# A change to a kernel

A Trainium2 kernel in Tile. Each change is traced through the code before it is run; then its result is given, and at the end why.

## The inputs

From the reference program:

~~~python
D_MODEL = 2048
BATCH = 1
SEQ = 256
DEPTH = 2
HEAD_DIM = 128
CHUNK = 128
QB = 128
N_A_GROUPS = 8
A_WIDTH = N_A_GROUPS * HEAD_DIM
N_B_HEADS = 8
DILATED_CONFIGS = ((128, 1), (512, 4), (2048, 16))
N_B_GROUPS = len(DILATED_CONFIGS)
B_WIDTH = N_B_HEADS * HEAD_DIM
MIX_WIDTH = A_WIDTH + B_WIDTH
IN_WIDTH = 2 * A_WIDTH + N_B_GROUPS * B_WIDTH + 2 * B_WIDTH
D_FF = -(-8 * D_MODEL // (3 * 256)) * 256
ROPE_THETA = 10000.0
EPS = 1e-6
kernel_name = "hybrid_gmlp_dilated_attn_block"
_drawn_inputs = setup_inputs
def setup_inputs(seed: int = 0) -> dict:
    key = jax.random.key(seed)
    ks = jax.random.split(key, 17)
    f32 = jnp.float32
    nrm = lambda k, shape, scale: jax.random.normal(k, shape, f32) * scale
    gain = lambda k, shape: 1.0 + 0.02 * jax.random.normal(k, shape, f32)
    return {
        "x": jax.random.normal(ks[0], (BATCH, SEQ, D_MODEL), f32),
        "mix_norm": gain(ks[1], (DEPTH, D_MODEL)),
        "w_in": nrm(ks[2], (DEPTH, D_MODEL, IN_WIDTH), D_MODEL ** -0.5),
        "a_ln_g": gain(ks[3], (DEPTH, N_A_GROUPS, HEAD_DIM)),
        "a_ln_b": nrm(ks[4], (DEPTH, N_A_GROUPS, HEAD_DIM), 0.02),
        "a_w_s": nrm(ks[5], (DEPTH, N_A_GROUPS, CHUNK, CHUNK), CHUNK ** -0.5),
        "a_b_s": gain(ks[6], (DEPTH, N_A_GROUPS, CHUNK)),
        "q_norm": gain(ks[7], (DEPTH, HEAD_DIM)),
        "k_norm": gain(ks[8], (DEPTH, HEAD_DIM)),
        "a_out_norm": gain(ks[9], (DEPTH, A_WIDTH)),
        "b_out_norm": gain(ks[10], (DEPTH, B_WIDTH)),
        "w_out": nrm(ks[11], (DEPTH, MIX_WIDTH, D_MODEL), MIX_WIDTH ** -0.5),
        "ffn_norm": gain(ks[12], (DEPTH, D_MODEL)),
        "w_gate": nrm(ks[13], (DEPTH, D_MODEL, D_FF), D_MODEL ** -0.5),
        "w_up": nrm(ks[14], (DEPTH, D_MODEL, D_FF), D_MODEL ** -0.5),
        "w_down": nrm(ks[15], (DEPTH, D_FF, D_MODEL), D_FF ** -0.5),
    }
def setup_inputs(seed=0):
    import zlib
    import numpy as np
    out = dict(_drawn_inputs(seed))
    spreads = {}
    factors = {'a_ln_g': 7.763,
     'a_ln_b': 7.719,
     'a_b_s': 4.954,
     'q_norm': 5.402,
     'k_norm': 5.722,
     'a_out_norm': 3.857,
     'b_out_norm': 3.748,
     'ffn_norm': 3.88}
    for name, (base, spread) in spreads.items():
        noise = np.random.default_rng([zlib.crc32(name.encode()), seed]).standard_normal(out[name].shape)
        drawn = base * np.exp(spread * noise) if base else spread * noise
        out[name] = __import__('jax').numpy.asarray(drawn.astype(out[name].dtype))
    for name, factor in factors.items():
        out[name] = (out[name] * factor).astype(out[name].dtype)
    return out
~~~

## The kernel

This version passes the check below. Parts that the changes do not touch are left out, as marked.

~~~python
from contextlib import ExitStack
import concourse.bass as bass
import concourse.tile as tile
from concourse import mybir
from concourse._compat import with_exitstack
from concourse.masks import make_identity
F32 = mybir.dt.float32
F32R = mybir.dt.float32r
BF16 = mybir.dt.bfloat16
ACTF = mybir.ActivationFunctionType
ALU = mybir.AluOpType
P = 128
D = 2048
SEQ = 256
NT = SEQ // P
DEPTH = 2
KD = D // P
NG = 8
NH = 8
HH = 4
W = 512
D_FF = 5632
NFF = D_FF // W
KFF = D_FF // P
A_WIDTH = 1024
DIL = ((128, 1), (512, 4), (2048, 16))
NQ = len(DIL)
EPS = 1e-6
BIG = 1e30
KC = 4
HK = 2
S_GU = 4
FORMS = ("11", "22", "S1", "S3", "S2", "12", "S4")
SLOTS = 22
PLAIN_RAW, PLAIN_RING = 3, 4
UNIT_RAW, UNIT_RING = 5, 6
CHUNKS = ((4, 4), (4, 4), (3, 2))
MM_NS = 227
FFN_LIMIT = 30000
H_NS = 4000
MARGIN_NS = 800
BACKLOG_NS = 4000
UNIT_NS = 3000
UNITS = 3
WARM = 9
X_NS = 3000
START_NS = 6000
class Queues:
    def __init__(self):
        self.pe = 0.0
        self.at = {"act": 0.0, "dve": 0.0, "pool": 0.0}
        self.chain = 0.0
    def spend(self, engine, ns):
        start = max(self.at[engine], self.chain, self.pe)
        self.at[engine] = start + ns
        self.chain = start + ns + 90
    def spend_pe(self, ns):
        self.pe = max(self.pe, self.chain) + ns
        self.chain = self.pe + 90
    def backlog(self):
        return max(self.at["act"], self.at["dve"]) - self.pe
class Engine:
    def __init__(self, queues, engine, name, cost):
        self._q, self._e, self._name, self._cost = queues, engine, name, cost
    def __getattr__(self, op):
        f = getattr(self._e, op)
        def call(**kw):
            n = 1
            for d in kw["out"].shape[1:]:
                n *= d
            self._q.spend(self._name, self._cost(op, n, kw))
            return f(**kw)
        return call
def act_cost(op, n, kw):
    return 150 + 0.84 * n + (0 if isinstance(kw.get("scale", 1.0), float) else 90)
def dve_cost(op, n, kw):
    if op == "bn_stats":
        n = 128
    return 120 + n * (0.52 if op == "tensor_scalar" else 1.05)
def pool_cost(op, n, kw):
    return 1000
class Lease:
    def __init__(self, q, n):
        self.q, self.free = q, [0.0] * n
    def can(self, n):
        return sum(f <= self.q.pe for f in self.free) >= n
    def take(self, n=1):
        if not self.can(n):
            yield lambda: self.can(n)
        self.free.sort()
        del self.free[:n]
    def give(self, n=1):
        self.free += [self.q.chain] * n
class Raw:
    def __init__(self, srcs, cap):
        self.srcs, self.cap, self.tile = srcs, cap, None
class Item:
    def __init__(self, slots, cap, prep, run):
        self.slots, self.cap, self.prep, self.run = slots, cap, prep, run
@with_exitstack
def trunk_kernel(ctx: ExitStack, tc: tile.TileContext, aps: dict):
    nc = tc.nc
    PSUM = bass.MemoryType.PSUM
    q = Queues()
    act = Engine(q, nc.scalar, "act", act_cost)
    dve = Engine(q, nc.vector, "dve", dve_cost)
    pool = Engine(q, nc.gpsimd, "pool", pool_cost)
# ... lines 108 to 113 left out
    const = ctx.enter_context(tc.tile_pool(name="const", bufs=1))
    gen = ctx.enter_context(tc.tile_pool(name="gen", bufs=SLOTS))
    tmp = ctx.enter_context(tc.tile_pool(name="tmp", bufs=2))
    st_p = ctx.enter_context(tc.tile_pool(name="st_p", bufs=32))
    mm_p = ctx.enter_context(tc.tile_pool(name="mm_p", bufs=4, space=PSUM))
    sc_p = ctx.enter_context(tc.tile_pool(name="sc_p", bufs=1, space=PSUM))
    sd_p = ctx.enter_context(tc.tile_pool(name="sd_p", bufs=2, space=PSUM))
    def slot(shape, dtype, name):
        return gen.tile(list(shape), dtype, tag="g", name=name)
    def t2(name, shape=(P, W), dtype=F32):
        return tmp.tile(list(shape), dtype, tag="t2", name=name)
    def stat(name, shape):
        return st_p.tile(list(shape), F32, tag="st", name=name)
    def side(name, shape=(P, 2, SEQ)):
        return sd_p.tile(list(shape), F32, tag="sd", name=name)
    ident = const.tile([P, P], F32, name="ident")
    mhalf = const.tile([P, 16], F32, name="mhalf")
    junk = const.tile([P, W], BF16, name="junk")
    masks = const.tile([P, NQ, P + SEQ], BF16, name="masks")
    mixg = const.tile([P, DEPTH, KD], F32, name="mixg")
    ffng = const.tile([P, DEPTH, KD], F32, name="ffng")
    aog = const.tile([P, DEPTH, NG], F32, name="aog")
    bog = const.tile([P, DEPTH, NH], F32, name="bog")
    bs = const.tile([P, DEPTH, NG], F32, name="bs")
    xs = [const.tile([P, D], F32, name=f"xs{t}") for t in range(NT)]
    def rsqrt(out, in_, scale, n):
        flat = 1
        for d in n:
            flat *= d
        s = stat("rsq", [P, *n])
        e = mhalf[:, :flat]
        if len(n) == 2:
            e = e.rearrange("p (a b) -> p a b", a=n[0])
        dve.tensor_scalar(out=s, in0=in_, scalar1=scale, scalar2=EPS, op0=ALU.mult, op1=ALU.add)
        pool.tensor_tensor(out=out, in0=s, in1=e, op=ALU.pow)
    def pause(ns):
        q.chain = max(q.chain, q.pe) + ns
        yield
    class Job:
        def __init__(self, steps, limit):
            self.steps = steps
            self.limit = limit
            self.t = q.pe
            self.when = None
        def step(self):
            saved, q.chain = q.chain, self.t
            try:
                self.when = next(self.steps)
            except StopIteration:
                jobs.remove(self)
            self.t, q.chain = q.chain, saved
    jobs = []
    def add(steps, limit=BACKLOG_NS):
        jobs.append(Job(steps, limit))
        jobs.sort(key=lambda job: -job.limit)
    def run_jobs(extra=0):
        for job in list(jobs):
            if job.t + MARGIN_NS <= q.pe and (job.when is None or job.when()):
                if q.backlog() <= job.limit + extra:
                    job.step()
    def drain(ready):
        stuck = 0
        while not ready():
            assert stuck < 2000, "operand is never made"
            stuck += 1
            q.pe += 100
            run_jobs(1000)
    def split_scaled(hi, lo, src, g):
        act.activation(out=hi, in_=src, func=ACTF.Copy, scale=g)
        dve.scalar_tensor_tensor(
            out=lo, in0=src, scalar=g, in1=hi.bitcast(F32), op0=ALU.mult, op1=ALU.subtract)
    def transpose_pair(src_of, c0, name):
        tp = side(name)
        for i in range(2):
            for t in range(NT):
                q.spend_pe(108)
                nc.tensor.transpose(
                    out=tp[:, i, t * P:(t + 1) * P], in_=src_of(t)[:, (c0 + i) * P:(c0 + i + 1) * P],
                    identity=ident)
        return tp
    def quad_T(src_of, put, g_of, name, free=lambda: None):
        yield from sd_lease.take(2)
        both = slot([P, 2, 4, SEQ], F32R, name)
        hi, lo = both[:, 0], both[:, 1]
        tps = [transpose_pair(src_of, 2 * pr, name + "p") for pr in range(2)]
        free()
        yield
        for pr in range(2):
            tp = tps[pr]
            if g_of is None:
                sl = slice(2 * pr, 2 * pr + 2)
                act.activation(out=hi[:, sl, :], in_=tp, func=ACTF.Copy)
                dve.tensor_tensor(
                    out=lo[:, sl, :], in0=tp, in1=hi[:, sl, :].bitcast(F32), op=ALU.subtract)
            else:
                for i in range(2):
                    k = 2 * pr + i
                    split_scaled(hi[:, k, :], lo[:, k, :], tp[:, i, :], g_of(k))
            sd_lease.give()
            if pr == 0:
                yield
        put(hi, lo)
    class Layer:
        pass
    layers = [Layer() for _ in range(DEPTH)]
    for l, L in enumerate(layers):
        L.l = l
        L.xT = {}
        L.fT = {}
        L.aT = {}
        L.bT = {}
        L.hT = {}
        L.kv = {}
        L.kvt = {}
        L.tab_ready = False
    def operand(table):
        def get(kt, t):
            drain(lambda: kt // 4 in table)
            hi, lo = table[kt // 4]
            sl = slice(t * P, (t + 1) * P)
            return hi[:, kt % 4, sl], lo[:, kt % 4, sl]
        return get
    def row_scale(ssq, n, width, name):
        r = const.tile([P, NT], F32, name=name)
        s = stat("rs", [P, NT])
        dve.tensor_reduce(out=s, in_=ssq, axis=mybir.AxisListType.X, op=ALU.add)
        rsqrt(r, s, 1.0 / width, (NT,))
        return r
    def layer_consts(L):
        l = L.l
        yield from pause(9000)
        yield from t2_lease.take(2)
        tabs = slot([P, 2, 4 * SEQ], F32, "tab")
        L.tab = tabs[:, 0, :].rearrange("p (a b t d) -> p a b t d", a=2, b=2, t=NT)
        cs = tabs[:, 1, :2 * NT * P].rearrange("p (j t d) -> p j t d", j=2, t=NT)
        nc.sync.dma_start(out=cs, in_=aps["cs"])
        g = [t2("gn", (P, 2, P)) for _ in range(2)]
        for i, nm in enumerate(("k_norm", "q_norm")):
            nc.sync.dma_start(out=g[i], in_=aps[nm][l].partition_broadcast(P))
        yield from pause(6000)
        for i in range(2):
            for j in range(2):
                for t in range(NT):
                    dve.scalar_tensor_tensor(
                        out=L.tab[:, j, i, t, :], in0=cs[:, j, t, :],
                        scalar=1.0 if i == 0 else -(P ** -0.5), in1=g[i][:, j, :],
                        op0=ALU.mult, op1=ALU.mult)
            t2_lease.give()
            yield
        L.tab_ready = True
        yield from pause(50000)
        ln = slot([P, 2, A_WIDTH], F32, "ln")
        L.lng, L.lnb = ln[:, 0, :], ln[:, 1, :]
        L.wsT = tabs[:, 1, :].rearrange("p (g d) -> p g d", g=NG)
        nc.sync.dma_start(out=L.lng, in_=aps["a_ln_g"][l].partition_broadcast(P))
        nc.sync.dma_start(out=L.lnb, in_=aps["a_ln_b"][l].partition_broadcast(P))
        nc.sync.dma_start(out=L.wsT, in_=aps["a_w_s"][l])
        yield from pause(9000)
        pool.affine_select(
            out=L.wsT, in_=L.wsT, pattern=[[0, NG], [1, P]], compare_op=ALU.is_ge, fill=0.0,
            base=0, channel_multiplier=-1)
    def qk_done(L, pair, first):
        def job(Z):
# ... lines 277 to 304 left out
            for t in range(NT):
                pn = pns[t]
                o = rot[:, NT + t, :].rearrange("p (h d) -> p h d", h=HH)
                A, B = (L.tab[:, j, 0 if first else 1:2, t, :] for j in range(2))
                hf = P // 2
                def each(tab):
                    n = tab.shape[2]
                    return tab.unsqueeze(2).to_broadcast([P, tab.shape[1], HH // tab.shape[1], n])
                def heads(a):
                    return a.rearrange("p (c h) d -> p c h d", c=A.shape[1])
# ... lines 315 to 340 left out
        def job(Z):
            vb = slot([P, 2, NT, W], F32, "vb")
            v, b_out = vb[:, 0], vb[:, 1]
            for t in range(NT):
                act.activation(out=v[:, t, :], in_=Z[t], func=ACTF.Copy, scale=L.r[:, t:t + 1])
            mm_lease.give(2)
            left = [HH * NT]
            for pair in (2 * half, 2 * half + 1):
                yield lambda: all((pair, w) in L.kv for w in ("k", 0, 1, 2))
                for h in range(2):
                    for t in range(NT):
                        yield from unit_lease.take()
                        yield from sc_lease.take()
                        add(attn_unit(L, pair, h, t, v, b_out, left), UNIT_NS)
                        yield
            yield lambda: not left[0]
            for t in range(NT):
                act.activation(
                    out=junk, in_=b_out[:, t, :], func=ACTF.Square,
                    accum_out=L.bss[:, t, half:half + 1])
            yield
            if half == 1:
                L.r_b = row_scale(L.bss, 2, 1024, f"rb{L.l}")
            yield from quad_T(
                lambda t: b_out[:, t, :], lambda hi, lo: L.bT.__setitem__(half, (hi, lo)),
                lambda k: bog[:, L.l, half * HH + k:half * HH + k + 1], "bT")
        return job
    def attn_unit(L, pair, h, t, v, b_out, left):
# ... lines 369 to 375 left out
        sc = sc_p.tile([P, 2 * W], F32, tag="sc", name="sc")
# ... lines 377 to 419 left out
    def gv_done(L, blk):
        def job(Z):
            yield from t2_lease.take(2)
            if blk == 0:
                L.vh = slot([P, 2, NT, HH, P], F32, "vh")
            vh = L.vh[:, blk]
            vg = []
            for t in range(NT):
                a = t2("vg")
                act.activation(out=a, in_=Z[t], func=ACTF.Gelu, scale=L.r[:, t:t + 1])
                vg.append(a)
            mm_lease.give(2)
            yield
            mv = stat("mv", [P, NT, HH, 2])
            for t in range(NT):
                for g in range(HH):
                    bst = stat("bst", [P, 6])
                    dve.bn_stats(out=bst, in_=vg[t][:, g * P:(g + 1) * P])
                    dve.bn_aggr(out=mv[:, t, g, :], in_=bst)
                yield
            rstd = stat("rstd", [P, NT, HH])
            rsqrt(rstd, mv[:, :, :, 1], 1.0, (NT, HH))
            yield
            for t in range(NT):
                for g in range(HH):
                    dve.tensor_scalar(
                        out=vh[:, t, g, :], in0=vg[t][:, g * P:(g + 1) * P],
                        scalar1=mv[:, t, g, 0:1], scalar2=rstd[:, t, g:g + 1],
                        op0=ALU.subtract, op1=ALU.mult)
                t2_lease.give()
                yield
                flat = vh[:, t, :, :].rearrange("p h d -> p (h d)")
                sl = slice(blk * W, (blk + 1) * W)
                dve.tensor_tensor(out=flat, in0=flat, in1=L.lng[:, sl], op=ALU.mult)
                dve.tensor_tensor(out=flat, in0=flat, in1=L.lnb[:, sl], op=ALU.add)
                yield
            L.kv["vh", blk] = vh
        return job
    def gu_done(L, blk):
        def job(Z):
            uo = slot([P, 2, NT, HH, P], F32, "uo")
            ug, ao = uo[:, 0], uo[:, 1]
            for t in range(NT):
                act.activation(
                    out=ug[:, t, :, :].rearrange("p h d -> p (h d)"), in_=Z[t], func=ACTF.Gelu,
                    scale=L.r[:, t:t + 1])
            mm_lease.give(2)
            yield lambda: ("vh", blk) in L.kv
            vh = L.kv["vh", blk]
            yield from sd_lease.take(2)
            gts = [side("gt", (P, 2, NT, P)) for pr in range(2)]
            for g in range(HH):
                q.spend_pe(427)
                nc.tensor.matmul(
                    out=gts[g // 2][:, g % 2, :, :], lhsT=L.wsT[:, blk * HH + g, :],
                    rhs=vh[:, :, g, :], start=True, stop=True)
            yield
            for g in range(HH):
                dve.scalar_tensor_tensor(
                    out=ao[:, :, g, :], in0=gts[g // 2][:, g % 2, :, :],
                    scalar=bs[:, L.l, blk * HH + g:blk * HH + g + 1], in1=ug[:, :, g, :],
                    op0=ALU.add, op1=ALU.mult)
                if g % 2:
                    sd_lease.give()
            yield
            rows = [ao[:, t, :, :].rearrange("p h d -> p (h d)") for t in range(NT)]
            for t in range(NT):
                act.activation(
                    out=junk, in_=rows[t], func=ACTF.Square, accum_out=L.ass[:, t, blk:blk + 1])
            yield from quad_T(
                lambda t: rows[t], lambda hi, lo: L.aT.__setitem__(blk, (hi, lo)),
                lambda k: aog[:, L.l, blk * HH + k:blk * HH + k + 1], "aT")
            if blk == 1:
                L.r_a = row_scale(L.ass, 2, 1024, f"ra{L.l}")
        return job
    class Forms:
        def __init__(self, halves, s):
            self.halves, self.s, self.ready = halves, s, set()
        def at(self, f):
            h = self.halves[FORMS.index(f)]
            return h[:, 0, :self.s, :], h[:, 1, :self.s, :]
        def get(self, f, k):
            drain(lambda: f in self.ready)
            hi, lo = self.at(f)
            return hi[:, k, :], lo[:, k, :]
    def form_halves(n, name):
        tiles = [slot([P, 2, 2, 4, P], F32R, name) for _ in range(n // 2)]
        return [t[:, h] for t in tiles for h in range(2)]
    def raw_T(src_of, dst, g_of, name, free=lambda: None):
        yield from sd_lease.take(2)
        tps = [transpose_pair(src_of, 2 * pr, name) for pr in range(2)]
        free()
        yield
        for pr in range(2):
            if g_of is None:
                act.activation(out=dst[:, 2 * pr:2 * pr + 2, :], in_=tps[pr], func=ACTF.Copy)
            else:
                for i in range(2):
                    k = 2 * pr + i
                    act.activation(
                        out=dst[:, k, :], in_=tps[pr][:, i, :], func=ACTF.Copy, scale=g_of(k))
            sd_lease.give()
            yield
    def make_forms(F, xg):
        def quarter(t, h):
            return xg[:, h, :F.s, t * P:(t + 1) * P]
        a11, a12, a21, a22 = quarter(0, 0), quarter(0, 1), quarter(1, 0), quarter(1, 1)
        def split(f, src):
            hi, lo = F.at(f)
            act.activation(out=hi, in_=src, func=ACTF.Copy)
            dve.tensor_tensor(out=lo, in0=src, in1=hi.bitcast(F32), op=ALU.subtract)
            F.ready.add(f)
        split("11", a11)
        split("22", a22)
        dve.tensor_tensor(out=a22, in0=a21, in1=a22, op=ALU.add)
        dve.tensor_tensor(out=a21, in0=a11, in1=a21, op=ALU.subtract)
        yield
        split("S1", a22)
        split("12", a12)
        dve.tensor_tensor(out=a11, in0=a22, in1=a11, op=ALU.subtract)
        dve.tensor_tensor(out=a12, in0=a12, in1=a11, op=ALU.subtract)
        yield
        split("S2", a11)
        split("S3", a21)
        split("S4", a12)
    def x_columns(j, ssq, put, g_of, scale_done):
        cols = slice(j * W, (j + 1) * W)
        for t in range(NT):
            act.activation(
                out=junk, in_=xs[t][:, cols], func=ACTF.Square, accum_out=ssq[:, t, j:j + 1])
        yield from put(j, lambda t: xs[t][:, cols], lambda k: g_of(4 * j + k))
        if j == D // W - 1:
            scale_done()
    def put_plain(table, name):
        def put(j, src_of, g_of):
            yield from quad_T(src_of, lambda hi, lo: table.__setitem__(j, (hi, lo)), g_of, name)
        return put
    def put_f(L):
        plain = put_plain(L.fT, "fT")
        def put(j, src_of, g_of):
            if j >= 2:
                yield from plain(j, src_of, g_of)
                return
            if j == 0:
                L.xg = slot([P, 2, 4, SEQ], F32, "xg")
            yield from raw_T(src_of, L.xg[:, j], g_of, "fTp")
            if j == 1:
                L.f_halves = form_halves(8, "fF")
                L.fF = Forms(L.f_halves, S_GU)
                yield from make_forms(L.fF, L.xg)
        return put
    def wout_done(L, j, part):
        def job(Z):
            yield lambda: hasattr(L, "r_" + part)
            cols = slice(j * W, (j + 1) * W)
            r = L.r_a if part == "a" else L.r_b
            for t in range(NT):
                dve.scalar_tensor_tensor(
                    out=xs[t][:, cols], in0=Z[t], scalar=r[:, t:t + 1], in1=xs[t][:, cols],
                    op0=ALU.mult, op1=ALU.add)
            mm_lease.give(2)
            yield
            if part == "a":
                def scale_done():
                    L.r2 = row_scale(L.fss, 4, D, f"r2{L.l}")
                yield from x_columns(j, L.fss, put_f(L), lambda k: ffng[:, L.l, k:k + 1], scale_done)
        return job
    class Chunk:
        def __init__(self, L, j0, n, s):
            self.L, self.j0, self.n, self.s = L, j0, n, s
            self.table, self.F, self.xg = {}, None, None
        def put_h(self, j, src_of, free):
            i = j - self.j0
            if i >= 2:
                yield from quad_T(
                    src_of, lambda hi, lo: self.table.__setitem__(i, (hi, lo)), None, "hT", free)
                return
            if i == 0:
                self.xg = slot([P, 2, 4, SEQ], F32, "xg")
            yield from raw_T(src_of, self.xg[:, i], None, "hTp", free)
            if i == 1:
                s = self.s
                if s < 4:
                    both = slot([P, 2, 2, 4 - s, SEQ], F32R, "hR")
                    rest = self.xg[:, :, s:, :]
                    for h in range(2):
                        act.activation(out=both[:, 0, h], in_=rest[:, h], func=ACTF.Copy)
                        dve.tensor_tensor(
                            out=both[:, 1, h], in0=rest[:, h], in1=both[:, 0, h].bitcast(F32),
                            op=ALU.subtract)
                    yield
                    flat = both.rearrange("p a h k t -> p a (h k) t")
                    self.table["r"] = (flat[:, 0], flat[:, 1])
                F = Forms(form_halves(6, "hF") + [self.L.f_halves[7]], s)
                self.F = F
                yield from make_forms(F, self.xg)
        def form(self, f, k):
            drain(lambda: self.F is not None)
            return self.F.get(f, k)
    def from_table(table, key, k):
        def get(t):
            drain(lambda: key in table)
            hi, lo = table[key]
            return hi[:, k, t * P:(t + 1) * P], lo[:, k, t * P:(t + 1) * P]
        return get
    def gu_bank(L, j, chunk):
        s = {}
        def done(n, t, bank):
            if n == 0:
                yield lambda: hasattr(L, "r2")
                yield from t2_lease.take(1)
                s[t] = t2("s")
                act.activation(out=s[t], in_=bank, func=ACTF.Silu, scale=L.r2[:, t:t + 1])
                mm_lease.give()
                return
            yield lambda: t in s
            dve.scalar_tensor_tensor(
                out=s[t], in0=bank, scalar=L.r2[:, t:t + 1], in1=s[t], op0=ALU.mult, op1=ALU.mult)
            mm_lease.give()
            s["n"] = s.get("n", 0) + 1
            if s["n"] < NT:
                return
            yield from pause(H_NS)
            yield from chunk.put_h(j, lambda t: s[t], lambda: t2_lease.give(2))
        return done
    def down_bank(L, pair, chunk, last):
        N = layers[L.l + 1] if L.l + 1 < DEPTH else None
        left = {0: NT, 1: NT}
        def done(n, t, bank):
            j = 2 * pair + n
            cols = slice(j * W, (j + 1) * W)
            dve.tensor_tensor(out=xs[t][:, cols], in0=bank, in1=xs[t][:, cols], op=ALU.add)
            mm_lease.give()
            if last and N is None:
                nc.sync.dma_start(out=aps["out"][t * P:(t + 1) * P, cols], in_=xs[t][:, cols])
            left[n] -= 1
            if not last or N is None or left[n]:
                return
            yield
            def scale_done():
                N.r = row_scale(N.xss, 4, D, f"r1{N.l}")
            yield from x_columns(
                j, N.xss, put_plain(N.xT, "xT"), lambda k: mixg[:, N.l, k:k + 1], scale_done)
        return done
    raws, items = [], []
    early_at = {}
    live = [0]
    n_raw = [0]
    n_prep = [0]
    held = [0]
    def dma_one(r):
        n = sum(src.shape[1] for src in r.srcs)
        r.tile = slot([P, n, W], F32, "raw")
        k = 0
        for src in r.srcs:
            nc.sync.dma_start(out=r.tile[:, k:k + src.shape[1], :], in_=src)
            k += src.shape[1]
        live[0] += 1
    def dma_more():
        while n_raw[0] < len(raws) and live[0] < raws[n_raw[0]].cap:
            dma_one(raws[n_raw[0]])
            n_raw[0] += 1
    def need(r):
        while r.tile is None:
            dma_one(raws[n_raw[0]])
            n_raw[0] += 1
        return r.tile
    def split_w(src, parts=1):
        n = src.shape[1]
        if 2 * n <= 4:
            both = slot([P, 2, n, W], F32R, "w")
            wh, wl = both[:, 0], both[:, 1]
        else:
            wh, wl = slot([P, n, W], F32R, "wh"), slot([P, n, W], F32R, "wl")
        saved, q.chain = q.chain, q.pe
        for k in range(parts):
            sl = slice(k * n // parts, (k + 1) * n // parts)
            act.activation(out=wh[:, sl, :], in_=src[:, sl, :], func=ACTF.Copy)
            dve.tensor_tensor(
                out=wl[:, sl, :], in0=src[:, sl, :], in1=wh[:, sl, :].bitcast(F32), op=ALU.subtract)
        q.chain = saved
        return wh, wl
    def w_sum(out, in0, in1, op):
        saved, q.chain = q.chain, q.pe
        dve.tensor_tensor(out=out, in0=in0, in1=in1, op=op)
        q.chain = saved
    def mm3(out, x, wh, wl, start, stop):
        hi, lo = x
        for n, (a, b) in enumerate(((hi, wh), (hi, wl), (lo, wh))):
            nc.tensor.matmul(
                out=out, lhsT=a, rhs=b, start=start and n == 0, stop=stop and n == 2,
                skip_group_check=True)
    def plain_block(src, kts, operand_of, done, first=None, limit=BACKLOG_NS):
        st = {}
        for i in range(0, len(kts), KC):
            r = Raw([src[kts[i] // KC]], PLAIN_RAW)
            raws.append(r)
            for h in range(0, KC, HK):
                def prep(it, parts=1, r=r, h=h):
                    it.w = split_w(need(r)[:, h:h + HK, :], parts)
                    if h + HK == KC:
                        live[0] -= 1
                def run(it, i=i, h=h):
                    if i + h == 0:
                        if first is not None:
                            add(layer_consts(first), 20000)
                        drain(lambda: len(mm_lease.free) >= 2)
                        del mm_lease.free[:2]
                        st["Z"] = [mm_p.tile([P, W], F32, tag="mm", name=f"Z{t}") for t in range(NT)]
                    wh, wl = it.w
                    for k in range(HK):
                        n = i + h + k
                        for t in range(NT):
                            mm3(st["Z"][t], operand_of(kts[n], t), wh[:, k, :], wl[:, k, :],
                                n == 0, n == len(kts) - 1)
                        q.pe += 3 * NT * MM_NS
                        run_jobs()
                    if i + h + HK == len(kts):
                        add(done(st["Z"]), limit)
                items.append(Item(1, PLAIN_RING, prep, run))
    def unit(s, quarter, plains, form, done, lead=1):
        bank = {}
        b11, b12, b22, b21 = (Raw([quarter(*kn)], UNIT_RAW) for kn in ((0, 0), (0, 1), (1, 1), (1, 0)))
        raws.extend((b11, b12, b22, b21))
        U = {}
        def new_bank(name):
            drain(lambda: mm_lease.free)
            mm_lease.free.pop(0)
            bank[name] = mm_p.tile([P, W], F32, tag="mm", name="C" + name)
        def copy(out, in_):
            saved, q.chain = q.chain, q.pe
            act.activation(out=out, in_=in_, func=ACTF.Copy)
            q.chain = saved
        def early():
            x11, x12, x22 = need(b11), need(b12), need(b22)
            U["e"] = slot([P, s, W], F32, "e")
            live[0] += 1
            w_sum(U["e"], x12, x11, ALU.subtract)
            w_sum(x12, x22, x12, ALU.subtract)
        def p1(it, parts=1):
            it.w = split_w(b11.tile)
            w_sum(b11.tile, b12.tile, b11.tile, ALU.add)
        def p5(it, parts=1):
            it.w = split_w(U["e"])
            live[0] -= 1
        def p6(it, parts=1):
            it.w = split_w(b11.tile)
        def p2(it, parts=1):
            w_sum(b11.tile, need(b21), b11.tile, ALU.subtract)
            it.w = split_w(b21.tile)
            live[0] -= 1
        def p7(it, parts=1):
            it.w = split_w(b12.tile)
            live[0] -= 1
        def p3(it, parts=1):
            it.w = split_w(b22.tile)
            live[0] -= 1
        def p4(it, parts=1):
            it.w = split_w(b11.tile)
            live[0] -= 1
        def product(it, f, name, start):
            wh, wl = it.w
            for k in range(s):
                x = form(f, k)
                mm3(bank[name], x, wh[:, k, :], wl[:, k, :], start and k == 0, k == s - 1)
                q.pe += 3 * MM_NS
                run_jobs()
        def r1(it):
            new_bank("1")
            product(it, "11", "1", True)
            new_bank("X")
            copy(bank["X"], bank["1"])
        def r5(it):
            new_bank("Z")
            product(it, "S1", "Z", True)
            U["s5"], U["s3"] = (tmp.tile([P, W], F32, tag="u", name=n) for n in ("s5", "s3"))
            copy(U["s5"], bank["Z"])
        def r6(it):
            product(it, "S2", "X", False)
            new_bank("Y")
            copy(bank["Y"], bank["X"])
        def r2(it):
            product(it, "12", "1", False)
        def r7(it):
            product(it, "S3", "X", False)
            copy(U["s3"], bank["X"])
        def r3(it):
            product(it, "S4", "Y", False)
            w_sum(bank["Z"], bank["Z"], U["s3"], ALU.add)
        def r4(it):
            product(it, "22", "X", False)
            w_sum(bank["Y"], bank["Y"], U["s5"], ALU.add)
        for p, r in ((p1, r1), (p5, r5), (p6, r6), (p2, r2), (p7, r7), (p3, r3), (p4, r4)):
            items.append(Item(1 if s <= 2 else 2, UNIT_RING, p, r))
        early_at[len(items) - 7 - lead] = early
        names = {(0, 0): "1", (1, 0): "Y", (0, 1): "X", (1, 1): "Z"}
        for i, (n, srcs, ops) in enumerate(plains):
            r = Raw(srcs, UNIT_RAW)
            raws.append(r)
            def prep(it, parts=1, r=r):
                it.w = split_w(need(r))
                live[0] -= 1
            def run(it, i=i, n=n, ops=ops):
                wh, wl = it.w
                for t in range(NT):
                    for k, op in enumerate(ops):
                        mm3(bank[names[n, t]], op(t), wh[:, k, :], wl[:, k, :], False, k == len(ops) - 1)
                        q.pe += 3 * MM_NS
                        run_jobs()
                    if i >= len(plains) - 2:
                        add(done(n, t, bank[names[n, t]]), FFN_LIMIT)
            items.append(Item(2, UNIT_RING, prep, run))
    for l, L in enumerate(layers):
        L.xss = const.tile([P, NT, 4], F32, name=f"xss{l}")
        L.fss = const.tile([P, NT, 4], F32, name=f"fss{l}")
        L.ass = const.tile([P, NT, 2], F32, name=f"ass{l}")
        L.bss = const.tile([P, NT, 2], F32, name=f"bss{l}")
        kd = list(range(KD))
        order = []
        for half in range(2):
            for pair in range(2):
                order += [qk_done(L, 2 * half + pair, True), qk_done(L, 2 * half + pair, False)]
                if pair == 0:
                    order.append(v_done(L, half))
        for blk in range(2):
            order += [gv_done(L, blk), gu_done(L, blk)]
        for j, done in enumerate(order):
            plain_block(aps["w_in"][l, j], kd, operand(L.xT), done, L if j == 0 else None)
        for j, part in ((0, "b"), (1, "b"), (0, "a"), (1, "a"), (2, "b"), (2, "a"), (3, "b"), (3, "a")):
            kts = list(range(8)) if part == "a" else list(range(8, 16))
            tab = operand(L.aT if part == "a" else L.bT)
            plain_block(
                aps["w_out"][l, j], kts, (lambda kt, t, tab=tab: tab(kt % 8, t)), wout_done(L, j, part),
                limit=FFN_LIMIT)
        j0 = 0
        for ci, (n, s) in enumerate(CHUNKS):
            chunk = Chunk(L, j0, n, s)
            for j in range(j0, j0 + n):
                gate, up = aps["w_gate"][l, j], aps["w_up"][l, j]
                plains = []
                for kt4 in (2, 3):
                    ops = [from_table(L.fT, kt4, k) for k in range(4)]
                    plains += [(0, [gate[kt4]], ops), (1, [up[kt4]], ops)]
                unit(S_GU, lambda k, n, w=(gate, up): w[n][k], plains,
                     lambda f, k, L=L: (drain(lambda: hasattr(L, "fF")), L.fF.get(f, k))[1],
                     gu_bank(L, j, chunk), 1 if j else 5)
            for pair in range(2):
                w = aps["w_down"][l, 2 * pair], aps["w_down"][l, 2 * pair + 1]
                plains = []
                if s < 4:
                    ops = [from_table(chunk.table, "r", k) for k in range(2 * (4 - s))]
                    plains += [(n_, [w[n_][j0 + i][:, s:, :] for i in range(2)], ops) for n_ in range(2)]
                for i in range(2, n):
                    ops = [from_table(chunk.table, i, k) for k in range(4)]
                    plains += [(n_, [w[n_][j0 + i]], ops) for n_ in range(2)]
                unit(s, lambda k, n, w=w, j0=j0, s=s: w[n][j0 + k][:, :s, :], plains, chunk.form,
                     down_bank(L, pair, chunk, ci == len(CHUNKS) - 1))
            j0 += n
    def prep_next(parts=1):
        it = items[n_prep[0]]
        it.prep(it, parts)
        n_prep[0] += 1
        held[0] += it.slots
        if n_prep[0] - 1 in early_at:
            early_at[n_prep[0] - 1]()
    def prep_more():
        while n_prep[0] < len(items) and held[0] + items[n_prep[0]].slots <= items[n_prep[0]].cap:
            prep_next()
            dma_more()
    def first_xT(L):
        nc.sync.dma_start(out=mixg, in_=aps["mix_norm"])
        stages = [slot([P, 2, 4, SEQ], F32, "xstage") for _ in range(2)]
        stage = [st[:, h] for st in stages for h in range(2)]
        parts = [(r, k, 1 if n == 0 and k < HK else HK)
                 for n in range(PLAIN_RAW) for r in (raws[n],)
                 for k in ((0, 1, 2) if n == 0 else (0, 2))]
        take = [2] + [1] * 7
        for h in range(KD // 2):
            sl = slice(h % 2 * 2, h % 2 * 2 + 2)
            nc.sync.dma_start(out=stage[h // 2][:, sl, :], in_=aps["xT"][h // 2][:, sl, :])
            for r, k, n in parts[:take[h]]:
                if r.tile is None:
                    r.tile = slot([P, KC, W], F32, "raw")
                    live[0] += 1
                    n_raw[0] += 1
# ... lines 905 to 937 left out
        L.r = row_scale(L.xss, 4, D, "r10")
# ... lines 939 to 953 left out
        q.chain = q.pe
        add(load, 20000)
        add(first_r(layers[0]), 20000)
        for n, it in enumerate(items):
# ... lines 958 to 963 left out
def _lay_w(a):
    import numpy as np
    l, k, n = a.shape
    a = a.reshape(l, k // (P * KC), KC, P, n // W, W)
    return np.ascontiguousarray(a.transpose(0, 4, 1, 3, 2, 5))
# ... lines 969 to 997 left out
def kernel(**inputs):
# ... lines 999 to 1003 left out
    def per_row(g):
        return np.ascontiguousarray(g.reshape(DEPTH, -1, P).transpose(2, 0, 1))
    def with_swap(g):
        h = P // 2
        return np.ascontiguousarray(
            np.stack([g, np.concatenate([g[:, h:], g[:, :h]], 1)], 1)).reshape(DEPTH, 2 * P)
# ... lines 1010 to 1034 left out
    for name, arr in arrays.items():
        feed[f"in_{name}"] = arr
        aps[name] = nc.dram_tensor(
            f"in_{name}", arr.shape, mybir.dt.from_np(arr.dtype), kind="ExternalInput").ap()
    aps["out"] = nc.dram_tensor("out_0", (SEQ, D), F32, kind="ExternalOutput").ap()
# ... lines 1040 to 1044 left out
~~~

## The check

Each version is built for the chip and then run in the instruction-level simulator with its race detector on. The run must end, and the outputs must be finite and agree with the reference within bounds. A version can fail by a data race, a semaphore race, a deadlock, NaN or inf, wrong values, a read of memory that it has not written, or a refusal by the build. The simulator fills memory that was never written with NaN and refuses most reads of bytes that still belong to an earlier tile. Tile gives a tile its slot at its first write; tiles of one tag take their slots in the order in which the code first writes them, while other ready work may be reordered; a deadlock over slots is found when the kernel is built.

## Change 1, to the kernel above

~~~diff
--- before.py
+++ after.py
@@ -30,14 +30,16 @@
 KC = 4
 HK = 2
 S_GU = 4
-FORMS = ("11", "22", "S1", "S3", "S2", "12", "S4")
+FORMS = ("11", "S3", "S1", "22", "S2", "12", "S4")
 SLOTS = 22
 PLAIN_RAW, PLAIN_RING = 3, 4
 UNIT_RAW, UNIT_RING = 5, 6
 CHUNKS = ((4, 4), (4, 4), (3, 2))
 MM_NS = 227
 FFN_LIMIT = 30000
-H_NS = 4000
+T_NS = 9000
+H_NS = 20000
+LAST_T_NS, LAST_H_NS = 2000, 5000
 MARGIN_NS = 800
 BACKLOG_NS = 4000
 UNIT_NS = 3000
@@ -149,6 +151,10 @@
     def pause(ns):
         q.chain = max(q.chain, q.pe) + ns
         yield
+    def until(pe):
+        q.chain = q.pe - MARGIN_NS
+        yield lambda: q.pe >= pe
+        q.chain = q.pe
     class Job:
         def __init__(self, steps, limit):
             self.steps = steps
@@ -191,13 +197,15 @@
                     out=tp[:, i, t * P:(t + 1) * P], in_=src_of(t)[:, (c0 + i) * P:(c0 + i + 1) * P],
                     identity=ident)
         return tp
-    def quad_T(src_of, put, g_of, name, free=lambda: None):
+    def quad_T(src_of, put, g_of, name, free=lambda: None, at=None):
         yield from sd_lease.take(2)
-        both = slot([P, 2, 4, SEQ], F32R, name)
-        hi, lo = both[:, 0], both[:, 1]
         tps = [transpose_pair(src_of, 2 * pr, name + "p") for pr in range(2)]
         free()
         yield
+        if at is not None:
+            yield from until(at)
+        both = slot([P, 2, 4, SEQ], F32R, name)
+        hi, lo = both[:, 0], both[:, 1]
         for pr in range(2):
             tp = tps[pr]
             if g_of is None:
@@ -520,28 +528,30 @@
                         out=dst[:, k, :], in_=tps[pr][:, i, :], func=ACTF.Copy, scale=g_of(k))
             sd_lease.give()
             yield
-    def make_forms(F, xg):
-        def quarter(t, h):
-            return xg[:, h, :F.s, t * P:(t + 1) * P]
-        a11, a12, a21, a22 = quarter(0, 0), quarter(0, 1), quarter(1, 0), quarter(1, 1)
-        def split(f, src):
-            hi, lo = F.at(f)
-            act.activation(out=hi, in_=src, func=ACTF.Copy)
-            dve.tensor_tensor(out=lo, in0=src, in1=hi.bitcast(F32), op=ALU.subtract)
-            F.ready.add(f)
-        split("11", a11)
-        split("22", a22)
-        dve.tensor_tensor(out=a22, in0=a21, in1=a22, op=ALU.add)
-        dve.tensor_tensor(out=a21, in0=a11, in1=a21, op=ALU.subtract)
+    def quarters(F, xg):
+        return [xg[:, h, :F.s, t * P:(t + 1) * P] for t in range(NT) for h in range(2)]
+    def form(F, f, src):
+        hi, lo = F.at(f)
+        act.activation(out=hi, in_=src, func=ACTF.Copy)
+        dve.tensor_tensor(out=lo, in0=src, in1=hi.bitcast(F32), op=ALU.subtract)
+        F.ready.add(f)
+    def first_forms(F, xg):
+        a11, a12, a21, a22 = quarters(F, xg)
+        form(F, "11", a11)
+        dve.tensor_tensor(out=a11, in0=a11, in1=a21, op=ALU.subtract)
+        form(F, "S3", a11)
+    def other_forms(F, xg):
+        a11, a12, a21, a22 = quarters(F, xg)
+        form(F, "22", a22)
+        dve.tensor_tensor(out=a21, in0=a21, in1=a22, op=ALU.add)
+        dve.tensor_tensor(out=a22, in0=a22, in1=a11, op=ALU.subtract)
         yield
-        split("S1", a22)
-        split("12", a12)
-        dve.tensor_tensor(out=a11, in0=a22, in1=a11, op=ALU.subtract)
-        dve.tensor_tensor(out=a12, in0=a12, in1=a11, op=ALU.subtract)
+        form(F, "S1", a21)
+        form(F, "12", a12)
+        dve.tensor_tensor(out=a12, in0=a12, in1=a22, op=ALU.subtract)
         yield
-        split("S2", a11)
-        split("S3", a21)
-        split("S4", a12)
+        form(F, "S2", a22)
+        form(F, "S4", a12)
     def x_columns(j, ssq, put, g_of, scale_done):
         cols = slice(j * W, (j + 1) * W)
         for t in range(NT):
@@ -563,10 +573,13 @@
             if j == 0:
                 L.xg = slot([P, 2, 4, SEQ], F32, "xg")
             yield from raw_T(src_of, L.xg[:, j], g_of, "fTp")
-            if j == 1:
+            if j == 0:
                 L.f_halves = form_halves(8, "fF")
-                L.fF = Forms(L.f_halves, S_GU)
-                yield from make_forms(L.fF, L.xg)
+                F = Forms(L.f_halves, S_GU)
+                first_forms(F, L.xg)
+                L.fF = F
+            else:
+                yield from other_forms(L.fF, L.xg)
         return put
     def wout_done(L, j, part):
         def job(Z):
@@ -589,30 +602,35 @@
             self.L, self.j0, self.n, self.s = L, j0, n, s
             self.table, self.F, self.xg = {}, None, None
         def put_h(self, j, src_of, free):
-            i = j - self.j0
+            i, end = j - self.j0, q.pe
+            last = i == self.n - 1 and self.n < 4
+            at = end + (LAST_H_NS if last else H_NS)
+            yield from until(end + (LAST_T_NS if last else T_NS))
             if i >= 2:
                 yield from quad_T(
-                    src_of, lambda hi, lo: self.table.__setitem__(i, (hi, lo)), None, "hT", free)
+                    src_of, lambda hi, lo: self.table.__setitem__(i, (hi, lo)), None, "hT", free, at)
                 return
             if i == 0:
                 self.xg = slot([P, 2, 4, SEQ], F32, "xg")
             yield from raw_T(src_of, self.xg[:, i], None, "hTp", free)
-            if i == 1:
-                s = self.s
-                if s < 4:
-                    both = slot([P, 2, 2, 4 - s, SEQ], F32R, "hR")
-                    rest = self.xg[:, :, s:, :]
-                    for h in range(2):
-                        act.activation(out=both[:, 0, h], in_=rest[:, h], func=ACTF.Copy)
-                        dve.tensor_tensor(
-                            out=both[:, 1, h], in0=rest[:, h], in1=both[:, 0, h].bitcast(F32),
-                            op=ALU.subtract)
-                    yield
-                    flat = both.rearrange("p a h k t -> p a (h k) t")
-                    self.table["r"] = (flat[:, 0], flat[:, 1])
-                F = Forms(form_halves(6, "hF") + [self.L.f_halves[7]], s)
-                self.F = F
-                yield from make_forms(F, self.xg)
+            yield from until(at)
+            if i == 0:
+                self.F = Forms(form_halves(6, "hF") + [self.L.f_halves[7]], self.s)
+                first_forms(self.F, self.xg)
+                return
+            s = self.s
+            if s < 4:
+                both = slot([P, 2, 2, 4 - s, SEQ], F32R, "hR")
+                rest = self.xg[:, :, s:, :]
+                for h in range(2):
+                    act.activation(out=both[:, 0, h], in_=rest[:, h], func=ACTF.Copy)
+                    dve.tensor_tensor(
+                        out=both[:, 1, h], in0=rest[:, h], in1=both[:, 0, h].bitcast(F32),
+                        op=ALU.subtract)
+                yield
+                flat = both.rearrange("p a h k t -> p a (h k) t")
+                self.table["r"] = (flat[:, 0], flat[:, 1])
+            yield from other_forms(self.F, self.xg)
         def form(self, f, k):
             drain(lambda: self.F is not None)
             return self.F.get(f, k)
@@ -639,7 +657,6 @@
             s["n"] = s.get("n", 0) + 1
             if s["n"] < NT:
                 return
-            yield from pause(H_NS)
             yield from chunk.put_h(j, lambda t: s[t], lambda: t2_lease.give(2))
         return done
     def down_bank(L, pair, chunk, last):
@@ -805,30 +822,47 @@
             copy(U["s3"], bank["X"])
         def r3(it):
             product(it, "S4", "Y", False)
-            w_sum(bank["Z"], bank["Z"], U["s3"], ALU.add)
         def r4(it):
             product(it, "22", "X", False)
+        def add_s3():
+            w_sum(bank["Z"], bank["Z"], U["s3"], ALU.add)
+        def add_s5():
             w_sum(bank["Y"], bank["Y"], U["s5"], ALU.add)
-        for p, r in ((p1, r1), (p5, r5), (p6, r6), (p2, r2), (p7, r7), (p3, r3), (p4, r4)):
-            items.append(Item(1 if s <= 2 else 2, UNIT_RING, p, r))
-        early_at[len(items) - 7 - lead] = early
-        names = {(0, 0): "1", (1, 0): "Y", (0, 1): "X", (1, 1): "Z"}
-        for i, (n, srcs, ops) in enumerate(plains):
+        def plain(i, mid=lambda: None, end=lambda: None):
+            n, srcs, ops = plains[i]
             r = Raw(srcs, UNIT_RAW)
             raws.append(r)
-            def prep(it, parts=1, r=r):
+            def prep(it, parts=1):
                 it.w = split_w(need(r))
                 live[0] -= 1
-            def run(it, i=i, n=n, ops=ops):
+            def run(it):
                 wh, wl = it.w
                 for t in range(NT):
                     for k, op in enumerate(ops):
                         mm3(bank[names[n, t]], op(t), wh[:, k, :], wl[:, k, :], False, k == len(ops) - 1)
                         q.pe += 3 * MM_NS
                         run_jobs()
-                    if i >= len(plains) - 2:
+                    (mid, end)[t]()
+                    if i >= 2:
                         add(done(n, t, bank[names[n, t]]), FFN_LIMIT)
             items.append(Item(2, UNIT_RING, prep, run))
+        def products(*pairs):
+            for p, r in pairs:
+                items.append(Item(1 if s <= 2 else 2, UNIT_RING, p, r))
+        names = {(0, 0): "1", (1, 0): "Y", (0, 1): "X", (1, 1): "Z"}
+        early_at[len(items) - lead] = early
+        products((p1, r1), (p5, r5), (p6, r6), (p2, r2))
+        if s == 4:
+            products((p7, r7), (p3, lambda it: (r3(it), add_s3())), (p4, lambda it: (r4(it), add_s5())))
+            for i in range(4):
+                plain(i)
+        else:
+            plain(1)
+            products((p7, r7), (p3, r3))
+            plain(3, add_s5, add_s3)
+            products((p4, r4))
+            plain(0)
+            plain(2)
     for l, L in enumerate(layers):
         L.xss = const.tile([P, NT, 4], F32, name=f"xss{l}")
         L.fss = const.tile([P, NT, 4], F32, name=f"fss{l}")
~~~

### Trace

1. Hunks in order.
 - Constants: `FORMS` is reordered; `T_NS`, `H_NS = 20000`, `LAST_T_NS`, `LAST_H_NS` control when jobs are emitted.
 - `until(pe)`: a generator that parks a job until the modelled PE time.
 - `quad_T`: the `gen` slot `both` is taken after the transposes; a new `at` delays the copies while two `sd` banks stay held.
 - `make_forms` becomes `quarters`, `form`, `first_forms`, `other_forms`, working in place in `xg`.
 - `put_f`: "11" and "S3" are formed at j = 0, the rest at j = 1.
 - `put_h`: the same split, with delays; the `pause(H_NS)` goes.
 - `unit`: `plain` and `products` helpers; for s < 4 the plains are interleaved in the order 1, 3, 0, 2, and the `s3`/`s5` adds move into plain(3).

2. Are the forms still right? `quarters` loops t outside h, giving (0,0), (0,1), (1,0), (1,1) = a11, a12, a21, a22. `first_forms` sets a11 := a11 − a21 = S3, touching only h = 0, which `raw_T` at index 0 has written. `other_forms` sets a21 := a21 + a22 = S1 and a22 := a22 − S3 = a22 + a21 − a11 = S2. It splits "12" before a12 := a12 − S2 = S4. These match the old values. "22" is split before a22 changes.

3. Does the new `FORMS` order break the shared half? Index 6 is still "S4", so a chunk's S4 goes to `[self.L.f_halves[7]]`, and `fF` uses halves 0 to 6. The tiles pair (11,S3), (S1,22), (S2,12), (S4,spare). The first pair is exactly what is written early. `unit`'s parameter `form` and the method `form` only shadow locally; `first_forms` sees the new function.

4. Slots: can the 22 `gen` slots run out? In units the raws hold 5 and the ring 6, so 11. In the third gate/up unit of a 4-block chunk, when `other_forms` runs, there are `fF` 4, `fT` 2, `xg` 1, `hF` 3: 10, total 21. In that chunk's down units: `fF` 4, `fT` 2, `hF` 3, `hT` 2: 11, total 22. In chunk (3, 2), unit j = 10: 4 + 2 + `xg` 1 + `hF` 3 + `hR` 1 = 11, total 22. These fit exactly. `early_at` was `len(items) - 7 - lead` after seven appends and is `len(items) - lead` before them: the same index. The raws are still appended in prep order, since `plain` appends at its place after b21.

5. Can the delays lock up the emission? `until` sets the chain to pe − 800 and yields a predicate on `q.pe`; `drain` adds 100 ns per trip for up to 2000 trips, 200 us, far beyond 20000. The t2 and sd leases held meanwhile return once pe advances. The two sd tiles are read by copies later in the code, and no printed PSUM user needs them first. This closes.

6. Does interleaving change the unit's sums at s = 2? The plains of the last chunk are 0:(n=0,"r"), 1:(n=1,"r"), 2:(n=0,i=2), 3:(n=1,i=2). plain(1) adds to Y and Z only, after `copy(U["s5"], bank["Z"])` in r5 and `copy(bank["Y"], bank["X"])` in r6. r7 then copies X into s3; X has no plain part yet. plain(3): t = 0 adds to Y, then `add_s5`; t = 1 adds to Z, then `add_s3`. r3 has already added S4 to Y. r4, plain(0) and plain(2) finish X and "1". The four outputs hold the same terms as before. Accumulating onto ACT-written banks relies on set written-bits; the Trainium skill says that engine writes leave the bits alone and matmuls set them, and each bank was last covered by full 512-column matmuls.

7. The finish order of the banks did change. `if i >= 2: add(done(...))` for s < 4 gives done(1,0), done(1,1) after plain(3), then done(0,0), done(0,1) after plain(2). Before, n = 0 finished first. Who depends on that? In `down_bank`, `j = 2 * pair + n`; with pair 1 of the last chunk of layer 0, column block j = 3 now finishes before j = 2. Each then runs `x_columns(j, N.xss, ...)`, which ends with `if j == D // W - 1: scale_done()`. `scale_done` is `N.r = row_scale(N.xss, 4, D, ...)`, a `tensor_reduce` over all four columns of `xss`. Column 2 is written only by the Square `accum_out=ssq[:, t, j:j + 1]` of j = 2. Nothing printed in `scale_done` waits for j = 2.

8. Is j = 2's Square nevertheless emitted first? Count `run_jobs` calls after done(1,1) is added. r4 at s = 2 gives 2, plain(0) 2 × 4 = 8, plain(2) 8: done(0,1) is added after call 18. Since `left[0]` needs both t, j = 2's Squares come a step later still, about call 20 or after.
 The j = 3 job: step 1 (the add) near call 2. Step 2 (Squares and eight transposes) even with about 3 us of DVE backlog falls near call 8; `spend_pe` moves `q.pe` itself up to the chain, so the job gains time without matmul progress. Step 3 (first pair) follows about two calls later, near 10. Step 4 (second pair, `put`, then `scale_done` in the same step) comes near call 15.
 Thus the reduce is emitted near call 15, before the Squares near 20. `sd` is free, as the last `put_h` and the `x_columns` jobs of pair 0 finished before. `FFN_LIMIT` 30000 does not hold the job back. The backlog is small here: the tail's preps are at most about 2.3 us of DVE each, beside plains of 5.4 us of PE.

9. Can Tile repair the order? It orders accesses as the code writes them; a reduce written before the Square is a read before the write, so the Square waits for the reduce. No printed line initialises layer 1's `xss`, a `const` tile with its own memory. `_in_order` and some main-loop lines are left out, but the printed `scale_done` reads column 2 unwritten. Those bytes hold NaN, the reduce gives NaN in `s`, `rsqrt` passes it on, and `L.r` of layer 1 scales every `Z` of `w_in`.

10. Remaining places: `put_f` follows the w_out "a" order 0, 1, 2, 3, so `r2` still comes after all of `fss`. `L.fF` is set after `first_forms`, so readers of "11" find it, and later forms wait on `ready`. `left[n]` per column is unaffected. In layer 1 `N` is None, so the order does no harm.

11. Weighing. Algebra, slots and leases close. The fault is the early `scale_done` at the layer boundary, which depends only on the emission model, with several calls of margin. Because the reduce reads NaN-filled bytes inside a live tile, not another tile's bytes, the likely first report is NaN in the statistic and onward. A report as a read of unwritten memory is the second possibility.

Verdict before the run: it produces NaN or inf (chance of passing: 13 in 100).

### Result

The version read memory that it had not written, or went out of bounds.

~~~text
RuntimeError: Attempt to read data for sbuf tensor xss1_91 (id: 21) accessed memory that's partially uninitialized
~~~

## Why change 1 failed

Another version passed the same check. Against the failing version:

~~~diff
--- before.py
+++ after.py
@@ -552,13 +552,15 @@
         yield
         form(F, "S2", a22)
         form(F, "S4", a12)
-    def x_columns(j, ssq, put, g_of, scale_done):
+    def x_columns(j, ssq, put, g_of, scale_done, done=set()):
         cols = slice(j * W, (j + 1) * W)
         for t in range(NT):
             act.activation(
                 out=junk, in_=xs[t][:, cols], func=ACTF.Square, accum_out=ssq[:, t, j:j + 1])
         yield from put(j, lambda t: xs[t][:, cols], lambda k: g_of(4 * j + k))
-        if j == D // W - 1:
+        done.add(j)
+        if len(done) == D // W:
+            done.clear()
             scale_done()
     def put_plain(table, name):
         def put(j, src_of, g_of):
~~~

The rule comes from the code and the message. The code must emit the sum over `N.xss` after all four of its columns, and the checker refuses a `tensor_reduce`'s read of unwritten bytes.

For s = 2 the new `unit` runs `plain(1)`, `plain(3)`, `plain(0)`, `plain(2)`, with `if i >= 2: add(done(...))`. The n = 1 banks are therefore finished first. In `down_bank`, `j = 2 * pair + n`, so in pair 1 of layer 0's last chunk column block 3 comes before block 2. `x_columns` for j = 3 reaches `if j == D // W - 1: scale_done()`, and `row_scale(N.xss, 4, D, ...)` reduces `xss1` while column 2 has no Square `accum_out` yet. Columns 0, 1 and 3 are written, hence "partially uninitialized". The message names only the tensor, but this `tensor_reduce` is its only printed reader, and the repair below moves only the call to `scale_done` that emits it.

In the passing kernel the same test stood, protected by the plains' order: n = 0 finished before n = 1.

The repair's `done.add(j)` and `if len(done) == D // W` call `scale_done` only after every block's Squares are emitted. This cures the order. A chip would be harmed too (not run): by the code the sum takes in whatever column 2 held, so layer 1's `N.r` is wrong.

The trace in hindsight. The cause was right; the kind of report ranked first was not. Steps 7 to 9 decided it: block 3 finishes before block 2, and nothing makes `scale_done` wait.

Step 11 is false in "the likely first report is NaN": the run stopped at the read itself, with `xss1_91` "partially uninitialized", which that step ranked second. Step 9's "the reduce gives NaN in `s`" and the verdict's "NaN or inf" fail in the same way: the read was refused before any NaN could pass on.

The counts recompute: 2 + 8 + 8 = 18 `run_jobs` calls before done(0,1), eight transposes, and slot totals of 21, 22 and 22. The calls near 10 and 15 in step 8 rest on an estimated backlog and on partly left-out main-loop lines. The result settles that the reduce came before column 2 was written, not at which call. The passing version, which differs only in `x_columns`, supports the closings of steps 2 to 6 in the simulator.

To carry over. When a change reorders which output blocks finish first, look for code that takes one index as "the last", such as `if j == D // W - 1`, and check that every other block's write is emitted before the reduction it triggers.
